# A change to a kernel

A Trainium2 kernel in raw Bass. Each change is traced through the code before it is run; then its result is given, and at the end why.

## The inputs

From the reference program:

~~~python
D_MODEL = 1024
BATCH = 1
SEQ = 256
DEPTH = 2
GRID_W = 64
CTX_LEN = 256
Q_BLOCK = 128
ROPE_BASE = 10000.0
EPS = 1e-6
MLA_HEADS = 8
MLA_NOPE = 64
MLA_ROPE = 32
MLA_QK = MLA_NOPE + MLA_ROPE
MLA_V = 64
MLA_Q_RANK = 384
MLA_KV_RANK = 256
GQA_HEADS = 8
GQA_KV_HEADS = 2
GQA_GROUP = GQA_HEADS // GQA_KV_HEADS
GQA_DIM = 64
FOUR_GROUPS = 4
FOUR_GROUP_DIM = 128
FOUR_WIDTH = FOUR_GROUPS * FOUR_GROUP_DIM
D_FF = 2816
CONV_W = 3
N_BRANCH = 3
KV_COLS = MLA_KV_RANK + MLA_ROPE + 2 * GQA_KV_HEADS * GQA_DIM
Q_COLS = MLA_Q_RANK + GQA_HEADS * GQA_DIM
FOUR_START = KV_COLS + Q_COLS
GATE_START = FOUR_START + FOUR_WIDTH
IN_COLS = GATE_START + N_BRANCH * D_MODEL
N_MIXERS = 3
D_HEAD = 64
ROT_DIM = D_HEAD // 4
ROPE_THETA = 500000.0
PLE_DIM = 256
RMS_EPS = 1e-6
NEG_INF = -1e30
N_NORMS = 8
A_PAIRS = ((128, 1), (512, 4), (2048, 16))
A_HEADS = 8
A_BLOCK = 64
B_HEADS = 16
B_KV_HEADS = 4
B_RADIUS = 128
B_BLOCK = 128
C_HEADS = 16
NA_ROWS = 8
NA_COLS = 16
NA_QC = 16
def setup_inputs(seed=0):
    out = dict(first_inputs(seed))
    for name, value in second_inputs(seed + 1).items():
        if name != "x":
            out[name + "_2"] = value
    return out
def setup_inputs(seed=0):
    import zlib
    import numpy as np
    out = dict(_drawn_inputs(seed))
    spreads = {}
    factors = {'g_norm1': 8.0,
     'g_norm2': 5.304,
     'g_cq': 8.0,
     'g_ckv': 8.0,
     'g_qn_mla': 8.0,
     'g_kn_mla': 8.0,
     'g_qn_gqa': 8.0,
     'g_kn_gqa': 8.0,
     'conv_b': 6.952,
     'b_sink_2': 8.0,
     'norm_g_2': 8.0}
    for name, (base, spread) in spreads.items():
        noise = np.random.default_rng([zlib.crc32(name.encode()), seed]).standard_normal(out[name].shape)
        drawn = base * np.exp(spread * noise) if base else spread * noise
        out[name] = __import__('jax').numpy.asarray(drawn.astype(out[name].dtype))
    for name, factor in factors.items():
        out[name] = (out[name] * factor).astype(out[name].dtype)
    return out
~~~

## The kernel

This version passes the check below. Parts that the changes do not touch are left out, as marked.

~~~python
from contextlib import ExitStack
import numpy as np
import concourse.bass as bass
from concourse import mybir
F32 = mybir.dt.float32
F32R = mybir.dt.float32r
ALU = mybir.AluOpType
ACT = mybir.ActivationFunctionType
AX_X = mybir.AxisListType.X
P = 128
T = 256
NT = T // P
D = 1024
KD = D // P
DEPTH = 2
EPS = 1e-6
GRID_W = 64
T_COS = T // 2 + 1
# ... lines 19 to 21 left out
GQA_H, GQA_KV, DH = 8, 2, 64
FG, FD = 4, 128
# ... lines 24 to 29 left out
C_QG = C_CQ + Q_RANK
C_F = C_QG + GQA_H * DH
C_GATE = C_F + FG * FD
IN_SPLITS = [(0, C_KG), (C_KG, C_CQ), (C_CQ, C_QG), (C_QG, C_F), (C_F, C_GATE)]
KV_SPLITS = IN_SPLITS[:2]
# ... lines 35 to 42 left out
SK, SN = 2, 512
# ... lines 44 to 46 left out
PAIRS = 3
CTX, LAT = 0, 1
# ... lines 49 to 55 left out
for _l in range(DEPTH):
# ... lines 57 to 61 left out
for _l in range(DEPTH):
    ROW_PARTS += [(f"kn{_l}", QK), (f"qn{_l}", QK), (f"kg{_l}", DH), (f"qg{_l}", DH)]
ROWS, N_ROWS = offsets(ROW_PARTS)
CONSTS, N_CONSTS = offsets([("ident", P), ("cs", NT * T), ("cd", FD), ("sd", FD),
# ... lines 66 to 72 left out
MODS = {(0, CTX): (0, 4, 8, (0, 1, 4, 8, 11, 14, 17, 19)), (0, LAT): (1, 0, 4, (0, 2, 4, 6)),
        (1, LAT): (1, 4, 8, (0, 2, 4, 6, 8, 10, 12, 14))}
MOD_SLOTS, MOD_W = 4, 32
COUNTS = ("n", "u", "x", "tk", "rq", "rr", "a", "v", "pn", "sa", "sd", "sq", "nt", "ng")
class Stage:
    def __init__(self, kind, counts, before, l=None, s=None, which=None, splits=None, full=None, kc=None, units=None,
                 w=None, conv=None, name=None, heads=None, chunks=None, part=None, j=None, half=None, dup=None, wide=None, blocks=None, pad=None, mod=None):
        self.kind, self.counts = kind, counts
        self.l, self.s, self.which, self.splits, self.full, self.kc, self.units = l, s, which, splits, full, kc, units
        self.w, self.conv, self.name, self.heads, self.chunks, self.part = w, conv, name, heads, chunks, part
        self.j, self.half, self.dup, self.wide, self.blocks, self.pad, self.mod = j, half, dup, wide, blocks, pad, mod
        (self.n, self.u, self.x, self.tk, self.rq, self.rr, self.a, self.v, self.pn, self.sa, self.sd,
         self.sq, self.nt, self.ng) = (before[k] for k in COUNTS)
def plan():
    out = []
    def add(kind, n=0, u=0, x=0, tk=0, rq=0, rr=0, a=0, v=0, pn=0, sa=0, sd=0, sq=0, nt=0, ng=0, **args):
        out.append((kind, dict(n=n, u=u, x=x, tk=tk, rq=rq, rr=rr, a=a, v=v, pn=pn, sa=sa, sd=sd, sq=sq, nt=nt, ng=ng), args))
    def gemm(kind, units, kc, **args):
        add(kind, n=units * len(slot_shapes(kc)), u=units, kc=kc, units=units, **args)
    def attend(name, heads, blocks, s, mod=None):
        used = sum(c["u"] for _, c, _ in out) + 1
        pad = (1 - used) % PAIRS
        add("attn", u=1 + pad, a=heads, tk=heads * blocks * 2 * P // SN, sa=heads // 2, name=name, s=s,
            heads=heads, blocks=blocks, pad=pad, mod=mod)
    add("mod", u=1, mod=(0, 0, 4, ()))
    for l in range(DEPTH):
        for s in (CTX, LAT):
            full = s == LAT or l < DEPTH - 1
            add("norm", rq=2, sq=2, nt=KD, ng=1, s=s, l=l, which="1")
            splits = IN_SPLITS if full else KV_SPLITS
            if not full:
                gemm("in", len(splits), KD, l=l, s=s, splits=splits)
# ... lines 105 to 118 stand in the diff
            if full:
# ... lines 120 to 132 stand in the diff
                gemm("br", 2, 4, l=l, part=0)
                add("four2", u=2, x=2, sd=4)
                gemm("br", 4, 4, l=l, part=1)
                out[-1][1]["rr"] = out[-1][1]["sa"] = 4
                add("gate_rows", u=1, x=1, l=l, s=s, part=2)
                gemm("wo1", 2, KD, s=s, w=("w_o", l))
                out[-1][1]["sq"] = 4
                add("norm", rq=2, nt=KD, ng=1, s=s, l=l, which="2")
                gemm("up", NF // 2, KD, l=l, w=("w_up", l), conv=True)
                out[-1][1]["v"] = NF
                add("gate_rows", u=1, x=1, l=l, s=s, part=5)
                gemm("down", 2, NF, s=s, w=("w_down", l), conv=True)
# ... lines 145 to 148 left out
    def ffn(l, j):
        normed(l, 4 * j, True)
        gemm("up", NF // 2, KD, w=("ffn_wi_2", l, j), conv=False)
        out[-1][1]["v"] = NF
        gemm("down", 2, NF, w=("ffn_wo_2", l, j), conv=False, l=l, j=4 * j + 1, half=0.5)
# ... lines 154 to 156 left out
    for l in range(DEPTH):
        ffn(l, 0)
        normed(l, 2)
        if l == 0:
            gemm("qkv", 3 * A_G * A_H * DH // SN, KD, w=("a_wqkv_2", 0))
            add("rope2", rr=2, heads=2 * A_G * A_H, dup=0)
            add("qkt", tk=A_G * A_H // 2, dup=0)
            attend("a", A_H, A_KEYS // P, LAT)
            gemm("wo2", 2, 4, w=("a_wo_2", 0), l=l, j=3, half=1.0)
        else:
            gemm("qkv", (B_H + 2 * B_KV) * DH // SN, KD, w=("b_wqkv_2", 0))
            add("rope2", rr=2, heads=B_H + B_KV, dup=1)
            add("qkt", tk=B_H // 4 + B_KV // 2, dup=1)
            attend("b", B_H, NT, LAT)
            gemm("wo2", 2, KD, w=("b_wo_2", 0), l=l, j=3, half=1.0)
# ... lines 172 to 175 left out
        gemm("pgate", 2, KD, w=("ple_gate_2", l), l=l, j=7)
        out[-1][1]["pn"] = 1
        gemm("pproj", 2, 2, w=("ple_proj_2", l), l=l, j=7, half=1.0)
        out[-1][1]["sq"] = 4
        gained(l, 7, 1.0)
    stages, before = [], dict.fromkeys(COUNTS, 0)
    for kind, counts, args in out:
        stages.append(Stage(kind, counts, before, **args))
        before = {k: before[k] + counts[k] for k in COUNTS}
# ... lines 185 to 189 left out
def turn_banks(st, s):
    per = st.blocks * 2 * P // SN
    return [st.tk + per * s + j for j in range(per)]
def lo_at(c):
    return 2 * c if c < 4 else c + 4 if c < 8 else 2 * (c - 8) + 1
# ... lines 195 to 199 left out
def loop_shape(st):
    per = len(slot_shapes(st.kc))
    if st.kind not in ("gates", "up", "qkv") or st.units < 2 * PAIRS:
        return 0, 0, st.units
    assert PAIRS * per % RAW == 0 and PAIRS * per % SPLIT == 0
    turns = st.units // PAIRS
    return turns, PAIRS, st.units - turns * PAIRS
def by_residue(st):
    return st.kind == "norm2" and (st.l, st.j) == (0, 2) or st.kind == "qkv" and st.w[0] == "a_wqkv_2"
def rounds(st, j, i, h, ring, lead=0):
    per = len(slot_shapes(st.kc))
    return i * (PAIRS * per // ring) + ((st.n + lead + j * per + h) // ring + 1)
def over_units(eng, st, body, chain=None, steps=0):
# ... lines 213 to 232 left out
def wait_count(eng, sem, value):
    if not isinstance(value, int) or value > 0:
        eng.wait_ge(sem, value)
# ... lines 236 to 250 left out
def build(nc, dram, out):
    with ExitStack() as ctx:
        def sem(name):
            return ctx.enter_context(nc.semaphore(name))
        def sb(name, shape):
            return ctx.enter_context(nc.sbuf_tensor(name, shape, F32))
        raw = sb("raw", [P, RAW, SK, SN])
        resid = [sb("resid_ctx", [P, NT, D]), sb("resid_lat", [P, NT, D])]
        consts = sb("consts", [P, N_CONSTS])
        cols = sb("cols", [P, N_COLS])
        rows = sb("rows", [P, N_ROWS])
        ones = sb("ones", [P, P])
        modT = sb("modT", [P, DEPTH, 6 * KD, 2])
        amul = sb("amul", [P, DEPTH, 2, KD, 2])
        silz = sb("silz", [P, KD, MOD_W])
        ms = sb("ms", [P, 2, 16])
        ssq = sb("ssq", [P, 2, 4])
        rs = sb("rs", [P, 2, 16])
        mhalf = sb("mhalf", [P, 16])
        nmx = sb("nmx", [P, 8])
        den = sb("den", [P, 16])
        rden = sb("rden", [P, 16])
# ... lines 273 to 278 stand in the diff
                with ExitStack() as lay:
                    if offset:
                        lay.enter_context(nc.sbuf_tensor(f"before_{name}", [P, offset], F32))
                    made.append(lay.enter_context(nc.sbuf_tensor(name, shape, dt)))
            sb(f"region_{tensors[0][0]}", [P, size])
            return made
        half = SPLIT * SK * SN
        whi, wlo, modw = region(2 * half, [
            ("whi", 0, [P, SPLIT, SK, SN], F32R), ("wlo", half, [P, SPLIT, SK, SN], F32R),
            ("modw", 0, [P, 2 * MOD_SLOTS, SK, SN], F32)])
        xn, gtB, crT, av, rsB, diag2, junk = region(3 * D, [
            ("xn", 0, [P, NT, D], F32), ("gtB", NT * D, [P, D], F32), ("crT", 0, [P, 2, 5, T], F32R),
            ("av", 0, [P, 2, 2, T], F32), ("rsB", 4 * T, [P, T], F32), ("diag2", 5 * T, [P, NT, P], F32),
            ("junk", 6 * T, [P, 2, T], F32)])
# ... lines 293 to 297 left out
        pp = sb("pp", [P, 3072])
# ... lines 299 to 305 left out
        sizes = [("qkv", NT * W_A), ("qT", 12 * T), ("kT", 12 * T), ("sm", 4 * 513), ("mask", N_MASK + N_ORDER), ("pT", DEPTH * 2 * T)]
        o2, n2 = offsets(sizes)
        (qkv1, qT1, qgT, gT, kT1, kgT, v1, vg, oThi1, oTlo1, fThi1, fTlo1,
         qkvA, qkvB, kdupB, sgate, sgained, qT2, kT2, sm, mask, order, pT, phi, plo, oThi2, oTlo2, fThi2, fTlo2) = region(max(n1, n2), [
# ... lines 310 to 328 left out
             ("b2_sm", o2["sm"], [P, 2, 2, 513], F32),
             ("b2_mask", o2["mask"], [P, NT, A_KEYS + T], F32),
             ("b2_order", o2["mask"] + N_MASK, [P, NT, NT, P], F32),
             ("b2_pT", o2["pT"], [P, DEPTH, 2, T], F32),
             ("b2_phi", 2048, [P, 2, T], F32R),
             ("b2_plo", 2048 + 2 * T, [P, 2, T], F32R),
             ("b2_ohi", 0, [P, KD, T], F32R),
             ("b2_olo", KD * T, [P, KD, T], F32R),
# ... lines 337 to 342 stand in the diff
        scratch = cbuf.reshape([P, 4 * T])
        osum = scratch[:, :].rearrange("p (z t) -> p z t", z=4)
        squared = xn[:, 0, :]
        modsum = fprod.reshape([P, 2 * T])[:, :]
        def const(name, n):
            return consts[:, CONSTS[name]:CONSTS[name] + n]
        ident = const("ident", P)
        dft_t = const("cs", NT * T).rearrange("p (t n) -> p t n", t=NT)
        rope_tab = {"m": (const("cm", NT * 16), const("sm", NT * 16), 16),
                    "g": (const("cg", NT * 32), const("sg", NT * 32), 32),
                    "2": (const("c2", NT * 8), const("s2", NT * 8), 8),
                    "2a": (const("c2a", NT * 8), const("s2a", NT * 8), 8)}
# ... lines 355 to 357 left out
        G0 = [ctx.enter_context(nc.psum_tensor(f"G{b}", [P, SN], F32)) for b in range(2)]
        S = ctx.enter_context(nc.psum_tensor("S", [P, 4 * SN], F32))
        TB = [ctx.enter_context(nc.psum_tensor(f"TB{b}", [P, SN], F32)) for b in range(2)]
        pairs = [[G0[0][:, :], G0[1][:, :]]] + [[S[:, (2 * z + b) * SN:(2 * z + b + 1) * SN] for b in range(2)] for z in range(2)]
        def acc(st, j, b):
            return pairs[(st.u + j) % PAIRS][b]
# ... lines 364 to 367 left out
        bank_free = [sem("bank0_free"), sem("bank1_free")]
        extra_done = [sem("extra0_done"), sem("extra1_done")]
# ... lines 370 to 396 left out
        four_hi = sem("four_hi")
# ... lines 398 to 444 left out
        def rows_base(st):
            full = st.full if st.kind in ("prep", "ctrans", "heads") else st.s == LAT or st.l < DEPTH - 1
            return 0 if full else C_ASIDE
# ... lines 448 to 460 left out
        def follows_mod(st):
            return st.kind == "gates" and st.part == 1
# ... lines 463 to 469 left out
        def lo_by_pool(st, n0):
            if st.kind in ("wo2", "gates") or st.kind == "down" and not st.conv or st.part is not None and st.kind in ("br", "in") and (st.kind, st.part) != ("br", 1):
                return False
            return n0 % SPLIT == SPLIT - 1
        def turned_banks(st):
            return TB[0][:, :], TB[1][:, :], acc(st, 1, 0), acc(st, 1, 1)
# ... lines 476 to 491 left out
        shared = [st for st in STAGES if st.kind == "prep" and st.full and st.s == LAT]
        def tail(st):
            return {"wo1": 2, "wo2": 2, "down": 0 if st.kind == "down" and inner(st) else 3}.get(st.kind, 0)
        def split_weights(st, j, i, k, on_slot, which=None):
# ... lines 496 to 503 left out
        def over_chunks(eng, st, split, before, between, after, chain=None, steps=0):
# ... lines 505 to 530 left out
        def hi_part(act, n0, n, raw_round, split_round):
# ... lines 532 to 534 left out
            act.copy(whi[:, n0 % SPLIT, z, w], raw[:, n0 % RAW, z, w]).then_inc(hi_done, 1)
# ... lines 536 to 599 left out
        def _(sp):
# ... lines 601 to 636 left out
            sp.dma_start(resid[CTX][:, :, :], dram["ctx"][0].rearrange("(t p) d -> p t d", p=P)).then_inc(ld_ctx, 16)
# ... lines 638 to 690 left out
        def _(pe):
            def mod_unit(st, i):
                g = mod_base[st] + i
                pe.wait_ge(mod_full[g % 2], 16 * MOD_SLOTS * SK * (g // 2 + 1))
                for c in range(SK):
                    for z in range(MOD_SLOTS):
                        mm = pe.matmul(G0[1][z * MOD_W:(z + 1) * MOD_W - 2 * i, :], silz[:, z * SK + c, 2 * i:MOD_W],
                                       modw[:, g % 2 * MOD_SLOTS + z, c, :], start=i == 0 and c == 0,
                                       stop=i == st.mod[2] - 1 and c == SK - 1, skip_group_check=True)
                mm.then_inc(mod_used, 1)
            def mod_fold(st):
                pe.wait_ge(mod_copied, mods.index(st) + 1)
                n = 2 * st.mod[2]
                for q in range(SN // P):
                    mm = pe.matmul(G0[1][:, q * n:(q + 1) * n], modsum[:, q * P:(q + 1) * P], fold[:, MOD_W // 2 - n:],
                                   start=True, stop=True, skip_group_check=True)
                mm.then_inc(mod_folded, 1)
            def turn_rows(st, n):
                pe.wait_ge(diag_done, NT * (st.ng + 1))
                if n == 2:
                    for b in range(2):
                        wait_count(pe, bank_free[b], st.u + 2 - PAIRS)
                for c in range(2):
                    c0 = (2 * n + c) * P
                    for t in range(NT):
                        mm = pe.matmul(turned_banks(st)[n][:, c * T + t * P:c * T + (t + 1) * P], resid[st.s][:, t, c0:c0 + P],
                                       diag2[:, t, :], start=True, stop=True, skip_group_check=True)
                mm.then_inc(turned_done, 2)
            def turn_sum(st):
                wait_count(pe, rows_ready, st.rr - 2 * NT)
                for t in range(NT):
                    for q in (0, 2, 1, 3):
                        mm = pe.matmul(half_turned(st, q)[:, t * P:(t + 1) * P], resid[LAT][:, t, q * P:(q + 1) * P], ident,
                                       start=t == 0 and q < 2, stop=False, is_transpose=True, skip_group_check=True)
                mm.then_inc(old_turned, 1)
                for t in range(NT):
                    pe.wait_ge(factor_diag, NT * seams.index(st) + t + 1)
                    for q in (0, 2, 1, 3):
                        mm = pe.matmul(half_turned(st, q)[:, t * P:(t + 1) * P], seam_rows(st)[:, t, q * P:(q + 1) * P], diag2[:, t, :],
                                       start=False, stop=True, skip_group_check=True)
                        if t == NT - 1 and q >= 2:
                            mm.then_inc(turned_done, 2)
# ... lines 733 to 743 left out
            def turn_by_row(st):
                for b in range(2):
                    wait_count(pe, bank_free[b], st.u + 2 - PAIRS)
                for t in range(NT):
                    pe.wait_ge(diag_done, NT * st.ng + t + 1)
                    for c in range(KD):
                        mm = pe.matmul(turned_banks(st)[c // 2][:, c % 2 * T + t * P:c % 2 * T + (t + 1) * P],
                                       resid[st.s][:, t, c * P:(c + 1) * P], diag2[:, t, :], start=True, stop=True, skip_group_check=True)
                        if t == NT - 1 and c % 2:
                            mm.then_inc(turned_done, 2)
            def product(st, hi, lo, fm, inner_unit=None):
# ... lines 755 to 757 left out
                if st.kind in ("br", "wo2"):
                    heads = before(st, "attn")
                    if branch:
                        spectrum = before(st, "four2")
                elif st.kind == "wo1":
                    merged = before(st, "br")
                def passes(b, j, r, kc, c0, n, first, last, fresh):
                    out_ = acc(st, j, b)
                    if not fm:
                        rows_ = slice(b * P, (b + 1) * P)
                        for c in range(kc):
                            w_hi, w_lo = whi[:, r, c, 0:n], wlo[:, r, c, 0:n]
                            h_hi, h_lo = hi[:, c0 + c, rows_], lo[:, c0 + c, rows_]
                            for z, (x, w) in enumerate(((h_hi, w_hi), (h_hi, w_lo), (h_lo, w_hi))):
# ... lines 772 to 775 left out
                                mm = pe.matmul(out_[:, 0:n], x, w, start=first and c == 0 and z == 0,
                                               stop=last and c == kc - 1 and z == 2, skip_group_check=True)
                        return mm
                    for m in range(2):
                        w0 = m * (SN // 2) + b * P if st.kind == "up" else (2 * b + m) * P
                        for c in range(kc):
# ... lines 782 to 786 left out
                            for z, (w, x) in enumerate(terms):
# ... lines 788 to 791 left out
                                mm = pe.matmul(out_[:, m * T:(m + 1) * T], w, x, start=first and c == 0 and m == 0 and z == 0,
                                               stop=last and c == kc - 1 and z == len(terms) - 1, skip_group_check=True)
                    return mm
                def unit(k, j, i):
                    n = st.splits[k][1] - st.splits[k][0] if st.kind == "in" else 4 * QK if st.kind == "uq" else SN
# ... lines 797 to 799 left out
                    for h, b in order_:
                        kc, r = shapes[h], (st.n + j * per + h) % SPLIT
                        fresh = (k if isinstance(k, int) else j) == 0 and split_by_chunk(st)
                        if b == 0:
# ... lines 804 to 810 left out
                            elif st.kind == "br" and k + branch == 4:
                                pe.wait_ge(opnd_dve, spectrum.sd + 2 * h + 2)
                            elif st.kind == "wo1" and k == 0:
                                pe.wait_ge(opnd_lo, merged.sa + h + 1)
                        if h == 0 and not (st.kind == "br" and st.part == 0):
                            wait_count(pe, bank_free[b], k + (st.u + 1 - PAIRS))
# ... lines 817 to 823 left out
                    if isinstance(k, int) and k == 0 and by_residue(st):
                        pe.wait_ge(rs_ready, st.rq)
                        pe.wait_ge(ld_mask, 48)
                        for to in range(NT):
                            for t in range(NT):
                                mm = pe.matmul(TB[0][:, to:to + 1], order[:, t, to, :], rs[:, t, 1:2], start=t == 0, stop=t == NT - 1)
                        mm.then_inc(order_done, 1)
# ... lines 831 to 834 left out
            def wait_operand(st):
                pe.wait_ge(opnd_lo, st.sa + st.counts["sa"])
                wait_count(pe, opnd_dve, st.sd + st.counts["sd"])
# ... lines 838 to 844 left out
            def attention(st):
                pairs_ = head_pairs(st)
                nb, n = st.blocks, 2 * len(pairs_)
                def scores(s):
# ... lines 849 to 866 left out
                    for both in zip(*parts):
                        for j, (q, k) in enumerate(both):
                            w = k.shape[-1]
                            mm = pe.matmul(S[:, at_[j]:at_[j] + w], q, k, start=True, stop=True, skip_group_check=True)
                            at_[j] += w
                    mm.then_inc(s_done, 1)
# ... lines 873 to 878 left out
                def values(s):
# ... lines 880 to 892 left out
                    for z in range(nb):
                        for j in range(2):
# ... lines 895 to 905 left out
                            mm = pe.matmul(G[j * DH:(j + 1) * DH, rows_q], v, turned_[:, j * nb + z, rows_q],
                                           start=z == 0, stop=z == nb - 1, skip_group_check=True)
                    if t == 1:
                        mm.then_inc(pair_done, 1)
                branches = STAGES[STAGES.index(st) + 1]
                wait_units(pe, bank_free, st.u)
                for s in range(n + VALUE_LAG):
# ... lines 913 to 918 left out
                    if st.mod and s == first_branch(st, n):
                        product(branches, oThi1, oTlo1, True, 0)
# ... lines 921 to 925 left out
            for st in STAGES:
# ... lines 927 to 949 left out
                elif st.kind == "ctrans":
                    pe.wait_ge(rows_ready, st.rr)
                    base = rows_base(st)
                    srcs = [base, base + P] + ([C_CQ + c * P for c in range(Q_RANK // P)] if st.full else [])
                    for n in range(st.counts["tk"]):
                        transposes(st.tk + n, [qkv1[:, t, c0:c0 + P] for c0 in srcs[2 * n:2 * n + 2] for t in range(NT)])
                elif st.kind == "ukv":
                    product(st, crT[:, 0], crT[:, 1], False)
                elif st.kind == "uq":
                    product(st, crT[:, 0, KV_RANK // P:], crT[:, 1, KV_RANK // P:], False)
                elif st.kind == "gqat":
                    transposes(st.tk, [kdup1[:, t, g].rearrange("p e d -> p (e d)") for g in range(GQA_KV) for t in range(NT)])
                    for n in range(1, st.counts["tk"]):
                        c0 = C_QG + (n - 1) * 2 * P
# ... lines 964 to 982 stand in the diff
                    for n in range(st.counts["tk"]):
                        src = kcat if n < 4 else qcat
                        h0 = 2 * (n % 4)
                        transposes(st.tk + n, [src[:, t, h * QK:(h + 1) * QK] for h in (h0, h0 + 1) for t in range(NT)], QK)
                    wait_transposed(pe, tr_free, st.tk + st.counts["tk"])
                elif st.kind == "qkt":
                    pe.wait_ge(rows_ready, st.rr)
# ... lines 990 to 996 left out
                    for n in range(st.counts["tk"]):
                        transposes(st.tk + n, blks[4 * n:4 * n + 4])
                    wait_transposed(pe, tr_free, st.tk + st.counts["tk"])
                elif st.kind == "attn":
                    attention(st)
                elif st.kind == "br":
                    if st.part == 0 and first_branch(before(st, "attn"), MLA_H + GQA_H) is not None:
                        product(st, oThi1, oTlo1, True, 1)
                    else:
                        product(st, oThi1, oTlo1, True)
                elif st.kind == "gate_rows":
                    pe.wait_ge(gate_diag, gates.index(st) + 1)
                    for b in range(2):
                        wait_count(pe, bank_free[b], st.u + 1 - PAIRS)
                        pe.matmul(acc(st, 0, b), ones[:, :], diag[st.part][:, b * SN:(b + 1) * SN], start=True, stop=True)\
                          .then_inc(extra_done[b], 1)
# ... lines 1013 to 1022 left out
        def _(act):
# ... lines 1024 to 1053 left out
            def hi_operand(st, c0, c1):
                act.copy(operand(st)[0][:, c0:c1, :], unsplit[:, c0:c1, :]).then_inc(opnd_hi, 1)
            def evac(q, parts):
                act.wait_ge(tr_done[0], q // 2 + 1)
                for src, dst, scale, bias in parts:
                    if scale is None:
                        ins = act.copy(dst, src)
# ... lines 1061 to 1084 left out
            for st in STAGES:
# ... lines 1086 to 1121 left out
                elif st.kind == "in":
                    def rows_in(k, j, i):
                        c0, c1 = st.splits[k]
                        bank(st, 0, k)
                        base = rows_base(st)
                        act.copy(qkv1[:, 0, base + c0:base + c1], acc(st, j, 0)[:, 0:c1 - c0]).then_inc(bank_free[0], 1)
# ... lines 1128 to 1132 left out
                elif st.kind == "gates":
                    prep = before(st, "prep")
                    if prep in shared and st.part == 0:
                        for t in range(NT):
                            for z, (c0, n) in enumerate(((0, KV_RANK), (C_CQ, Q_RANK))):
                                if t or z:
                                    act.wait_ge(rows_squared, 4 * shared.index(prep) + 2 * t + z)
                                act.activation(squared[:, 0:n], qkv1[:, t, c0:c0 + n], ACT.Square, scale=n ** -0.5,
                                               accum_out=ms[:, t, z:z + 1]).then_inc(rows_squared, 1)
                    def scaled_rows(prep):
                        for t in range(NT):
                            act.wait_ge(rs_ready, prep.rq + t + 1)
                            act.copy(vg[:, prep.s * NT + t], qkv1[:, t, C_VG:C_CQ].rearrange("p (k d) -> p k d", d=DH))
                            for z, (c0, n) in enumerate(((0, KV_RANK), (C_CQ, Q_RANK))):
                                c = slice(c0, c0 + n)
                                ins = act.activation(qkv1[:, t, c], qkv1[:, t, c], ACT.Copy, scale=rs[:, t, z:z + 1])
                            ins.then_inc(rows_scaled, 1)
                    def sigmoids(k, j, i):
                        if k == 1 and prep in shared and st.part == 0:
                            scaled_rows(prep)
                        for b in range(2):
                            bank(st, b, k)
                            act.activation(gT[:, at((st.part * st.units + k) * 4 + 2 * b, 2), :], acc(st, j, b).rearrange("p (m t) -> p m t", m=2),
                                           ACT.Sigmoid).then_inc(bank_free[b], 1)
                    units(st, sigmoids)
                elif st.kind == "ukv":
                    def kv_rows(k, j, i):
                        bank(st, 0, k)
                        split_kv(act.copy, st, k, 0).then_inc(bank_free[0], 1)
                    units(st, kv_rows)
                elif st.kind == "uq":
                    def q_rows(k, j, i):
                        bank(st, 0, k)
# ... lines 1166 to 1181 stand in the diff
                    scale = 1.0 if st.name == "own" else DH ** -0.5
                    hi = operand(st)[0]
                    pair0 = st.a // 2
                    def spread(p):
                        act.wait_ge(pair_done, pair0 + p + 1)
                        act.copy(osum[:, 2 + p % 2, :], value_bank(st, p)[:, T:2 * T]).then_inc(rden_spread, 1)
                    def sums_hi(p):
                        act.wait_ge(pair_free, pair0 + p + 1)
                        act.copy(hi[:, pairs_[p][2], :], osum[:, p % 2, :]).then_inc(opnd_hi, 1)
# ... lines 1191 to 1227 left out
                elif st.kind == "gate_rows":
                    act.wait_ge(extra_done[0], st.x + 1)
                    act.copy(gtB[:, 0:SN], acc(st, 0, 0)).then_inc(bank_free[0], 1)
                elif st.kind == "up" and st.conv:
                    def middle(k, j, i):
                        for b in range(2):
# ... lines 1234 to 1236 left out
                            for a in range(2):
                                n = k * 2 + (b + a * NF)
                                ins = act.activation(cbuf[:, b, a, :], acc(st, j, b)[:, a * T:(a + 1) * T], ACT.Identity,
# ... lines 1240 to 1245 left out
                    def silu_and_hi(k, j, i):
                        silu(k, 1)
                        for b in range(2):
                            act.wait_ge(ffn_done, k * 2 + (st.v + b + 3))
                            act.copy(fThi1[:, at(k * 2 + b), :].rearrange("p a t -> p (a t)"), fprod[:, b, :]).then_inc(fhi_done, 1)
                    over_chunks(act, st, lambda k, j, i, which: split_weights(st, j, i, k, lambda *slot: hi_part(act, *slot), which),
                                middle, lambda k, j, i: silu(k, 0), silu_and_hi)
                elif st.kind == "up":
                    def chunk2(k, j, i):
                        if isinstance(k, int) and k == 0:
                            act.wait_ge(rsum_done, wides.index(st) + 1)
                            act.copy(rsB[:, :], TB[0][:, 0:T]).then_inc(rsb_ready, 1)
# ... lines 1258 to 1260 left out
                        for b in range(2):
                            act.wait_ge(ffn_done, k * 2 + (st.v + b + 3))
                            act.copy(fThi2[:, at(k * 2 + b), :].rearrange("p a t -> p (a t)"), fprod[:, b, :]).then_inc(fhi_done, 1)
                    units(st, chunk2)
                elif st.kind == "qkv":
                    rows_out = qkvA if st.w[0] == "a_wqkv_2" else qkvB
                    w = 2 if by_residue(st) else 1
                    def rows0(k, j, i):
                        if isinstance(k, int) and k == 0 and by_residue(st):
                            act.wait_ge(order_done, 1)
                            act.copy(rs[:, :, 2], TB[0][:, 0:NT]).then_inc(rsa_ready, 1)
                            act.wait_ge(rsa_ready, 1)
                        bank(st, 0, k)
                        act.activation(rows_out[:, 0, at(k * SN, SN)], acc(st, j, 0), ACT.Copy, scale=rs[:, 0, w:w + 1])\
# ... lines 1275 to 1277 left out
                elif st.kind == "wo2" or st.kind == "down" and not st.conv:
                    def squares(k, b):
# ... lines 1280 to 1282 left out
                        act.activation(scratch[:, b * SN:(b + 1) * SN], acc(st, k, b), ACT.Square,
                                       scale=D ** -0.5 / st.half, accum_out=ssq[:, b, k:k + 1]).then_inc(sq_done, 1)
                    split_and_square(st, squares, 2 if st.kind == "down" else 1)
                elif st.kind == "pgate":
                    def gate_out(k, j, i):
                        for b in range(2):
                            bank(st, b, k)
                            act.activation(sgate[:, b, k * SN:(k + 1) * SN], acc(st, j, b), ACT.Sigmoid, scale=rs[:, b, 1:2])\
# ... lines 1291 to 1319 left out
                elif st.counts["n"]:
                    units(st)
                    if st.kind == "br" and st.part:
# ... lines 1323 to 1326 left out
        def _(dve):
# ... lines 1328 to 1468 left out
            def times_gain(st, k, b):
                c = slice(k * SN, (k + 1) * SN)
                dve.tensor_tensor(ybuf[:, b, c], acc(st, k, b), gtB[:, c], ALU.mult).then_inc(bank_free[b], 1)
            def gated(st, k, b):
                tmp = scratch[:, b * SN:(b + 1) * SN]
                bank(st, b, k)
                dve.tensor_tensor(tmp, acc(st, k, b), gtB[:, at(k * SN, SN)], ALU.mult).then_inc(bank_free[b], 1)
# ... lines 1476 to 1520 left out
            for l in range(DEPTH):
# ... lines 1522 to 1545 left out
            for st in STAGES:
# ... lines 1547 to 1616 left out
                elif st.kind == "in":
                    def rows_in(k, j, i):
                        c0, c1 = st.splits[k]
                        bank(st, 1, k)
                        base = rows_base(st)
                        dve.tensor_copy(qkv1[:, 1, base + c0:base + c1], acc(st, j, 1)[:, 0:c1 - c0]).then_inc(bank_free[1], 1)
# ... lines 1623 to 1625 left out
                    if st.part in (0, 2):
                        work = prep_rows(before(st, "prep")) if st.part == 0 else head_rows(before(st, "heads"))
# ... lines 1628 to 1643 left out
                elif st.kind == "uq":
                    def q_rows(k, j, i):
                        bank(st, 1, k)
                        dve.tensor_copy(qcat[:, 1, k * 4 * QK:(k + 1) * 4 * QK], acc(st, j, 1)[:, 0:4 * QK]).then_inc(bank_free[1], 1)
                    units(st, q_rows)
                elif st.kind == "gates":
                    rows_work = head_rows(before(st, "heads")) if st.part else prep_rows(before(st, "prep"))
                    def lo_and_rows(n0, *slot):
                        lo_part(dve, n0, *slot)
                        next(rows_work, None)
                    over_units(dve, st, lambda k, j, i: split_weights(st, j, i, k, lo_and_rows))
# ... lines 1655 to 1673 stand in the diff
                    wait_units(dve, bank_free, st.u)
                    for t in range(NT):
                        x3 = rows2[:, t, 0:st.heads * DH].rearrange("p (h d) -> p h d", h=st.heads)[:, :, 0:ROT]
                        rope(x3, x3, "2" if st.dup else "2a", t, st.heads, pp[:, 0:1536], pp[:, 1536:3072])
                        if st.dup:
                            k3 = rows2[:, t, B_H * DH:(B_H + B_KV) * DH].rearrange("p (h d) -> p h d", h=B_KV)
                            for e in range(2):
# ... lines 1681 to 1746 left out
                elif st.kind == "br":
                    if st.part:
                        gate_matrix(gates[[z.u > st.u for z in gates].index(True)])
                    def merge(n, j, i):
                        k = n + 2 * st.part
                        for b in range(2):
                            bank(st, b, n)
                            m = (k % 2) * 4 + 2 * b
                            src = acc(st, j, b).rearrange("p (m t) -> p m t", m=2)
# ... lines 1756 to 1770 left out
                    if st.part:
                        dve.wait_ge(rows_ready, st.rr + 4)
                elif st.kind == "gate_rows":
                    dve.wait_ge(extra_done[1], st.x + 1)
                    dve.tensor_copy(gtB[:, SN:D], acc(st, 0, 1)).then_inc(bank_free[1], 1)
# ... lines 1776 to 1795 left out
                elif st.kind == "up" and st.conv:
                    gate_matrix(gates[[z.u > st.u for z in gates].index(True)])
                    def taps(k, j, b):
                        v = k * 2 + (st.v + b)
                        def tap(a, w):
# ... lines 1801 to 1804 left out
                            return dve.scalar_tensor_tensor(
                                cbuf[:, b, a, o], acc(st, j, b)[:, a * T + s_.start:a * T + s_.stop],
# ... lines 1807 to 1823 left out
                elif st.kind == "up":
                    def times(k, j, i):
                        if isinstance(k, int) and k == 0:
                            dve.wait_ge(rsb_ready, wides.index(st) + 1)
                        for b in range(2):
                            bank(st, b, k)
                            dve.tensor_tensor(av[:, b], acc(st, j, b).rearrange("p (a t) -> p a t", a=2),
# ... lines 1831 to 1876 left out
                elif st.kind == "pproj":
                    def embed(k, j, i):
                        for b in range(2):
                            bank(st, b, k)
                            c = slice(k * SN, (k + 1) * SN)
                            dve.tensor_tensor(ybuf[:, b, c], acc(st, j, b), sgate[:, b, c], ALU.mult).then_inc(embedded, 1)
                        for b in range(2):
                            c = slice(k * SN, (k + 1) * SN)
                            dve.tensor_tensor(sgained[:, b, c], acc(st, j, b), sgained[:, b, c], ALU.mult).then_inc(bank_free[b], 1)
# ... lines 1886 to 1907 left out
        def _(pool):
# ... lines 1909 to 1913 left out
            for st in STAGES:
                if st is first2:
# ... lines 1916 to 1919 left out
                    pool.dma_start(pT[:, :, :, :], dram["pT"].rearrange("p (l c t) -> p l c t", l=DEPTH, c=2)).then_inc(ld_mask, 16)
# ... lines 1921 to 1958 left out
                if st.kind == "attn":
                    for p, (_, _, c) in enumerate(head_pairs(st)):
                        hi, lo_ = operand(st)
                        pool.wait_ge(opnd_hi, st.sa + p + 1)
                        minus(lo_[:, lo_at(c) if st.name == "own" else c, :], osum[:, p % 2, :], hi[:, c, :]).then_inc(opnd_lo, 1)
# ... lines 1964 to 1977 left out
def tables():
# ... lines 1979 to 1984 left out
    cd, sd = dft(FD)
# ... lines 1986 to 2040 left out
~~~

## The check

Each version is built for the chip and then run in the instruction-level simulator with its race detector on. The run must end, and the outputs must be finite and agree with the reference within bounds. A version can fail by a data race, a semaphore race, a deadlock, NaN or inf, wrong values, a read of memory that it has not written, or a refusal by the build. The simulator fills memory that was never written with NaN and refuses most reads of bytes that still belong to an earlier tile.

## Change 1, to the kernel above

~~~diff
--- before.py
+++ after.py
@@ -105,14 +105,13 @@
                 continue
             if l == DEPTH - 1:
                 add("prep", rq=2, rr=2, l=l, s=CTX, full=False)
-                gemm("in", 2, KD, l=l, s=s, splits=splits[:2], part=0)
+                gemm("in", 3, KD, l=l, s=s, splits=splits[:3], part=0)
                 add("ctrans", tk=1, sa=1, l=l, full=False)
-                gemm("in", 1, KD, l=l, s=s, splits=splits[2:3], part=1)
+                gemm("in", 1, KD, l=l, s=s, splits=splits[3:4], part=1)
                 add("gqat", tk=1, s=CTX, full=False)
                 gemm("ukv", 2, 2, l=l, s=CTX)
                 add("heads", rq=2, rr=2, l=l, s=CTX, full=False)
-                gemm("in", 2, KD, l=l, s=s, splits=splits[3:], part=2)
-                add("mlat", tk=4, s=CTX, full=False)
+                gemm("in", 1, KD, l=l, s=s, splits=splits[4:], part=2)
             else:
                 gemm("in", len(splits), KD, l=l, s=s, splits=splits)
             add("prep", rq=2, rr=2, l=l, s=s, full=full)
@@ -120,13 +119,19 @@
                 gemm("gates", 3 * D // SN // 2, KD, l=l, part=0)
             add("ctrans", tk=3 if full else 1, sa=2 if full else 1, sd=1 if full else 0, l=l, full=full)
             add("gqat", tk=3 if full else 1, s=s, full=full)
+            if l == DEPTH - 1 and full:
+                add("mlat", tk=4, s=CTX, full=False)
+            elif full:
+                add("four1", u=1, x=1, part=0)
             gemm("ukv", 2, 2, l=l, s=s)
             if full:
                 gemm("uq", 2, 3, l=l)
             add("heads", rq=2, rr=2, l=l, s=s, full=full)
             if full:
                 gemm("gates", 3 * D // SN // 2, KD, l=l, part=1)
-                add("four1", u=2, x=2)
+                if l == DEPTH - 1:
+                    add("four1", u=1, x=1, part=0)
+                add("four1", u=1, x=1, part=1)
             add("mlat", tk=8 if full else 4, s=s, full=full)
             if full:
                 attend("own", MLA_H + GQA_H, 2 if s == CTX else 4, s, mod=MODS[l, s])
@@ -273,6 +278,7 @@
         cbuf = sb("cbuf", [P, 2, 2, T])
         sil = sb("sil", [P, 2, T])
         fprod = sb("fprod", [P, 2, T])
+        spectra = sb("spectra", [P, 2, T])
         def region(size, tensors):
             made = []
             for name, offset, shape, dt in tensors:
@@ -337,6 +343,7 @@
              ("b2_fhi", 0, [P, NF, T], F32R),
              ("b2_flo", NF * T, [P, NF, T], F32R)])
         fourAB = xn.reshape([P, NT * D])[:, :].rearrange("p (g n) -> p g n", g=FG)
+        spectrum = [spectra[:, g, :] if g < 2 else fourAB[:, g, 0:T] for g in range(FG)]
         yT = kT1[:, :, T:2 * T]
         diag = {2: pp[:, 2 * KD * P:3 * KD * P], 5: xn[:, 0, :]}
         kdup1 = sil.reshape([P, 2 * T])[:, :].rearrange("p (t k e d) -> p t k e d", t=NT, e=2, d=DH)
@@ -964,19 +971,19 @@
                         transposes(st.tk + n, [qkv1[:, t, c:c + P] for c in (c0, c0 + P) for t in range(NT)])
                     wait_operand(before(st, "ctrans"))
                 elif st.kind == "four1":
-                    for g in range(FG):
-                        b, c0 = g % 2, C_F + g * FD
-                        wait_count(pe, bank_free[b], st.u + g // 2 + 1 - PAIRS)
+                    for b in range(2):
+                        c0 = C_F + (2 * st.part + b) * FD
+                        wait_count(pe, bank_free[b], st.u + 1 - PAIRS)
                         for t in range(NT):
-                            mm = pe.matmul(acc(st, g // 2, b)[:, 0:T], qkv1[:, t, c0:c0 + FD], dft_t[:, t, :], start=t == 0, stop=t == NT - 1)
+                            mm = pe.matmul(acc(st, 0, b)[:, 0:T], qkv1[:, t, c0:c0 + FD], dft_t[:, t, :], start=t == 0, stop=t == NT - 1)
                         mm.then_inc(extra_done[b], 1)
                 elif st.kind == "four2":
                     for g in range(FG):
                         b = g % 2
                         wait_count(pe, bank_free[b], st.u + g // 2 + 1 - PAIRS)
-                        pe.matmul(acc(st, g // 2, b)[:, 0:T_COS], const("cd", FD), fourAB[:, g, 0:T_COS], start=True, stop=True,
+                        pe.matmul(acc(st, g // 2, b)[:, 0:T_COS], const("cd", FD), spectrum[g][:, 0:T_COS], start=True, stop=True,
                                   skip_group_check=True)
-                        pe.matmul(acc(st, g // 2, b)[:, T_COS:T], const("sd", FD), fourAB[:, g, T_COS:T], start=True, stop=True,
+                        pe.matmul(acc(st, g // 2, b)[:, T_COS:T], const("sd", FD), spectrum[g][:, T_COS:], start=True, stop=True,
                                   skip_group_check=True).then_inc(extra_done[b], 1)
                 elif st.kind == "mlat":
                     pe.wait_ge(rows_ready, st.rr)
@@ -1166,16 +1173,15 @@
                         act.copy(qcat[:, 0, k * 4 * QK:(k + 1) * 4 * QK], acc(st, j, 0)[:, 0:4 * QK]).then_inc(bank_free[0], 1)
                     units(st, q_rows)
                 elif st.kind == "four1":
-                    for g in (0, 2):
-                        act.wait_ge(extra_done[0], st.x + g // 2 + 1)
-                        act.copy(fourAB[:, g, 0:T], acc(st, g // 2, 0)[:, 0:T]).then_inc(bank_free[0], 1)
+                    act.wait_ge(extra_done[0], st.x + 1)
+                    act.copy(spectrum[2 * st.part], acc(st, 0, 0)[:, 0:T]).then_inc(bank_free[0], 1)
                 elif st.kind == "four2":
                     for g in range(FG):
                         act.wait_ge(extra_done[g % 2], st.x + g // 2 + 1)
                         act.copy(fourAB[:, g, T:], acc(st, g // 2, g % 2)[:, 0:T]).then_inc(bank_free[g % 2], 1)
                     for g in range(FG):
                         act.wait_ge(four_sums, 3 * (FG * fours.index(st) + g + 1))
-                        act.copy(oThi1[:, 8 + g, :], fourAB[:, g, 0:T]).then_inc(four_hi, 1)
+                        act.copy(oThi1[:, 8 + g, :], spectrum[g]).then_inc(four_hi, 1)
                 elif st.kind == "attn":
                     pairs_ = head_pairs(st)
                     width, n = st.blocks * P, 2 * len(pairs_)
@@ -1655,19 +1661,18 @@
                     for _ in rows_work:
                         pass
                 elif st.kind == "four1":
-                    for g in (1, 3):
-                        dve.wait_ge(extra_done[1], st.x + g // 2 + 1)
-                        dve.tensor_copy(fourAB[:, g, 0:T], acc(st, g // 2, 1)[:, 0:T]).then_inc(bank_free[1], 1)
+                    dve.wait_ge(extra_done[1], st.x + 1)
+                    dve.tensor_copy(spectrum[2 * st.part + 1], acc(st, 0, 1)[:, 0:T]).then_inc(bank_free[1], 1)
                 elif st.kind == "four2":
                     for g in range(FG):
                         dve.wait_ge(bank_free[g % 2], st.u + g // 2 + 1)
-                        even, odd, whole = fourAB[:, g, T:T + T_COS], fourAB[:, g, T + T_COS:], fourAB[:, g, 0:T]
+                        even, odd, whole = fourAB[:, g, T:T + T_COS], fourAB[:, g, T + T_COS:], spectrum[g]
                         dve.tensor_tensor(whole[:, 1:T_COS - 1], even[:, 1:T_COS - 1], odd, ALU.subtract).then_inc(four_sums, 1)
                         dve.tensor_tensor(whole[:, T_COS:], even[:, T_COS - 2:0:-1], odd[:, ::-1], ALU.add).then_inc(four_sums, 1)
                         dve.tensor_copy(whole[:, 0:T_COS:T_COS - 1], even[:, 0:T_COS:T_COS - 1]).then_inc(four_sums, 1)
                     for g in range(FG):
                         dve.wait_ge(four_hi, FG * fours.index(st) + g + 1)
-                        dve.tensor_tensor(oTlo1[:, lo_at(8 + g), :], fourAB[:, g, 0:T], oThi1[:, 8 + g, :].bitcast(F32),
+                        dve.tensor_tensor(oTlo1[:, lo_at(8 + g), :], spectrum[g], oThi1[:, 8 + g, :].bitcast(F32),
                                           ALU.subtract).then_inc(opnd_dve, 1)
                 elif st.kind == "rope2":
                     rows2 = qkvB if st.dup else qkvA
~~~

### Trace

1. The hunks in order.
 - Plan, layer 1, the latent "in" with the context work between its parts: "in" part 0 takes splits 0-2 (3 units), part 1 takes split 3, part 2 takes split 4. The context `mlat` leaves this block.
 - Plan, latent work: the context `mlat` (tk=4) goes after `gqat` in layer 1. In layer 0 a `four1` part 0 (u=1, x=1) goes there. Part 1 follows `gates` part 1; in layer 1 both parts stand there.
 - Buffers: new `spectra` [P, 2, 256] F32; `spectrum[g]` is `spectra` for g 0, 1 and `fourAB[:, g, 0:T]` for g 2, 3.
 - PE: `four1` runs two groups per stage; `four2` reads `spectrum`.
 - ACT and DVE: `four1` does one copy each; `four2` sums and hi/lo parts use `spectrum`.

2. Do the "in" parts still cover every column? KV_COLS is 256+32+256 = 544, so the latent column edges include 544 (C_CQ), 928 (C_QG), 1440 (C_F) and 1952 (C_GATE). Part 0 writes 0..928, part 1 928..1440, part 2 1440..1952. The units are 3+1+1 = 5, as before (2+1+2), so n and u after the block are unchanged. `st.splits[k]` indexes 0..2, then 0, then 0; all exist.

3. Does an earlier latent write hit the context rows held at `C_ASIDE`? `rows_base` puts context rows there; the value is left out. Split 2 now precedes context `ctrans`, and split 3 precedes `gqat`. Context `gqat` (tk=1) reads `kdup1`, which lies in `sil`, so split 3 does not touch its source. If the aside began at C_GATE-544 = 1408, split 3 would meet only 1408..1440, after the PE transposes of `ctrans`. Split 4 still follows `heads`, but it is now the first unit of part 2, alongside `head_rows`. Whether those rows read the aside is in left-out lines, so no fault is shown.

4. What changes for the context `mlat`? Its PE text waits `rows_ready >= st.rr`. `st.rr` now also counts the latent `prep`, a stricter wait than before; that prep's rows are run by DVE during `gates` part 0, before this stage on DVE. No cycle arises, because the latent `ctrans` before it already waits for the same 2 increments.

5. Does the transpose numbering hold? Let X be tk before the old context `mlat`. Before: context mlat X..X+3, latent ctrans X+4..X+6, gqat X+7..X+9. Now: ctrans X..X+2, gqat X+3..X+5, mlat X+6..X+9, then the latent mlat from X+10 either way. The counts come from `before`, and printed evacuation waits such as `q // 2 + 1` use the same q. The total is unchanged and the numbers stay consecutive.

6. Is `kcat` intact when the context `mlat` reads it? Its writers include `split_kv` in `ukv` and the head rows. The next `ukv` is latent and comes after this `mlat`; PE matmuls complete in program order (the Trainium skill, TensorE page), and its ACT copies need that product. One remaining candidate is the latent `prep`, now between context `heads` and the reads. The body of `prep_rows` and the place of `kcat` are left out. The printed prep-related work writes `qkv1`, `vg`, `squared` and `ms`; `squared` is `xn[:, 0, :]`, allocated outside `pp`. This stays the largest unseen dependency.

7. Why does part 0 need its own buffer in layer 0? `crT` covers floats 0..2560 of the xn region, since [2, 5, 256] is 2560. `fourAB` g=0 sits at 0..256 and g=1 at 512..768, both inside live `crT` until `uq` ends. `spectrum[0]` and `spectrum[1]` are in `spectra`, so part 0 before `ukv` leaves `crT` alone. Part 1 writes 1024..1280 and 1536..1792, after `uq` and `gates` part 1 on PE. Its copies wait for `extra_done`, which PE raises after those products. The overlap question is closed by that wait.

8. Are columns C_F..C_GATE ready for early part 0 in layer 0? Let U be u at "in". It uses 5 units and `gates` part 0 uses 3 (3072/512/2), so `four1` has u = U+8. Its own waits ask U+6 per bank. Group 0 reads row 1, written by DVE under `bank_free[1]`, while waiting only on `bank_free[0]`. However `gates` k=2 waited on both banks for 2+(U+5)+1-3 = U+5, which covers all five "in" units. Both rows are written.

9. Do counters and PSUM pairs match? Old `four1`: u=2, x=2. New: two stages of u=1, x=1. Part 0 waits `extra_done >= st.x+1`, and part 1, with st.x one higher, waits one higher. ACT increments `bank_free[0]` once and DVE `bank_free[1]` once per stage. In layer 0 `ukv`, `uq` and `gates` part 1 start one pair later; all index through `acc(st, j, b)`. `gates` has 3 units, below 2*PAIRS = 6, so no runtime loop is rotated. At `attn` the total u, hence `pad`, is unchanged.

10. Are the `four2` accesses ordered? PE reads 0..129 and 129..256 of each spectrum. The copies into `spectra` raised `bank_free`, and `four2` waits at st.u-2, later than both `four1` stages because `attn` and `br` part 0 add at least 3 units between. DVE overwrites `whole` only after `bank_free[g % 2] >= st.u+g//2+1`, raised by ACT after `extra_done`. For g=0 the three writes cover 1..128, 129..256, and 0 and 128: all 256 columns. ACT waits 3 sums per group, and DVE's lo part waits `four_hi`. Every old use of the in-place half is renamed.

11. Is `spectra` free when the next stream fills it? The last readers in context `four2` are ACT hi copies and DVE lo subtractions. `br` part 1 waits `opnd_dve` up to `spectrum.sd + 2*h + 2`, and `four2` adds sd=4, so PE has seen those reads finish. The latent `four1` copies follow PE work after that.

12. Are operands and space sound? The new slices are [P, 256] F32 in SBUF, sources are one F32 PSUM bank, and all start at partition 0. Negative steps apply only to `even` and `odd`, unchanged. `spectra` adds 2 KiB per partition. The total cannot be formed from printed lines.

13. The riskiest printed new access is part 0 reading `qkv1` row 1 early in layer 0; it closes on `wait_count(pe, bank_free[b], k + (st.u + 1 - PAIRS))`. The write beside live `crT` closes on the `spectrum` list. The postponed `kcat` read and the single-unit part 2 rest on unseen row code and leave a moderate chance of a race or wrong values. No printed line leads to a failure, so the forecast is a pass.

Verdict before the run: it passes the check (chance of passing: 70 in 100).

### Result

The version passed the check.

## Why change 1 passed

A near version read memory that it had not written, or went out of bounds:

~~~text
RuntimeError: Attempt to read data for sbuf tensor crT (id: 34) accessed memory that's potentially conflicting with
  - xn (line 287, 
~~~

From that version to this one (the hunks that bear on the fault; 3 others are left out):

~~~diff
--- before.py
+++ after.py
@@ -279,4 +279,5 @@
         sil = sb("sil", [P, 2, T])
         fprod = sb("fprod", [P, 2, T])
+        spectra = sb("spectra", [P, 2, T])
         def region(size, tensors):
             made = []
@@ -343,4 +344,5 @@
              ("b2_flo", NF * T, [P, NF, T], F32R)])
         fourAB = xn.reshape([P, NT * D])[:, :].rearrange("p (g n) -> p g n", g=FG)
+        spectrum = [spectra[:, g, :] if g < 2 else fourAB[:, g, 0:T] for g in range(FG)]
         yT = kT1[:, :, T:2 * T]
         diag = {2: pp[:, 2 * KD * P:3 * KD * P], 5: xn[:, 0, :]}
@@ -1173,5 +1175,5 @@
                 elif st.kind == "four1":
                     act.wait_ge(extra_done[0], st.x + 1)
-                    act.copy(fourAB[:, 2 * st.part, 0:T], acc(st, 0, 0)[:, 0:T]).then_inc(bank_free[0], 1)
+                    act.copy(spectrum[2 * st.part], acc(st, 0, 0)[:, 0:T]).then_inc(bank_free[0], 1)
                 elif st.kind == "four2":
                     for g in range(FG):
@@ -1661,9 +1663,9 @@
                 elif st.kind == "four1":
                     dve.wait_ge(extra_done[1], st.x + 1)
-                    dve.tensor_copy(fourAB[:, 2 * st.part + 1, 0:T], acc(st, 0, 1)[:, 0:T]).then_inc(bank_free[1], 1)
+                    dve.tensor_copy(spectrum[2 * st.part + 1], acc(st, 0, 1)[:, 0:T]).then_inc(bank_free[1], 1)
                 elif st.kind == "four2":
                     for g in range(FG):
                         dve.wait_ge(bank_free[g % 2], st.u + g // 2 + 1)
-                        even, odd, whole = fourAB[:, g, T:T + T_COS], fourAB[:, g, T + T_COS:], fourAB[:, g, 0:T]
+                        even, odd, whole = fourAB[:, g, T:T + T_COS], fourAB[:, g, T + T_COS:], spectrum[g]
                         dve.tensor_tensor(whole[:, 1:T_COS - 1], even[:, 1:T_COS - 1], odd, ALU.subtract).then_inc(four_sums, 1)
                         dve.tensor_tensor(whole[:, T_COS:], even[:, T_COS - 2:0:-1], odd[:, ::-1], ALU.add).then_inc(four_sums, 1)
~~~

The dangerous move is `add("four1", u=1, x=1, part=0)` placed before `ukv` and `uq` in layer 0. `crT` is `[P, 2, 5, T]` at offset 0 of the xn region, so it fills floats 0 to 2559. `fourAB` views the same region: its group 0 result occupies 0 to 255 and its group 1 result 512 to 767. `ukv` reads `crT[:, 0]` and `uq` reads `crT[:, 0, KV_RANK // P:]` after that stage.

The line that keeps this right is `spectrum = [spectra[:, g, :] if g < 2 else fourAB[:, g, 0:T] for g in range(FG)]`. Part 0 then writes only `spectra`. Part 1 still writes `fourAB`, but after `gates` part 1, behind `extra_done`.

The near version copied to `fourAB[:, 2 * st.part, 0:T]` and `fourAB[:, 2 * st.part + 1, 0:T]`. Its message says a read of `crT` met memory conflicting with `xn`. That rule, a refusal to read bytes another tensor has taken, comes from the check and the message. The message names the two tensors; the reader is likely the `ukv` or `uq` product.

The kernel before the change used `fourAB` too, protected by running `four1` after `uq` and `gates` part 1.

A chip run of either version: not run.

The trace in hindsight. The forecast was right. Step 7 decided it: it places groups 0 and 1 at 0..256 and 512..768 inside live `crT` (2·5·256 = 2560 floats) and credits `spectra`. Step 13 ranks that point second, behind the `qkv1` row 1 read of step 8, whose count U+5 holds. Steps 3 and 6 rested on left-out lines: the value of `C_ASIDE`, `head_rows`, `prep_rows` and the place of `kcat`. Step 12 could not form the space total. The pass settles these doubts for the build and the simulator only.

To carry over. When a stage that writes a view of a shared region is moved ahead of stages that still read another tensor there, compute both element ranges and check that the early results go to separate storage until the last read.
